# A change to a kernel

A Trainium2 kernel in raw Bass. Each change is traced through the code before it is run; then its result is given, and at the end why.

## The inputs

From the reference program:

~~~python
D_MODEL = 1024
BATCH = 1
SEQ = 512
DEPTH = 1
RET_HEADS = D_MODEL // 256
RET_QK_DIM = D_MODEL
RET_V_DIM = 2 * D_MODEL
RET_HEAD_QK = RET_QK_DIM // RET_HEADS
RET_HEAD_V = RET_V_DIM // RET_HEADS
RET_CHUNK = 128
ROPE_BASE = 10000.0
GN_EPS = 1e-5
CONV_DIM = D_MODEL
CONV_WIDTH = 31
LN_EPS = 1e-5
RMS_EPS = 1e-6
IN_SPLITS = (RET_QK_DIM, RET_QK_DIM, RET_V_DIM, RET_V_DIM, CONV_DIM, CONV_DIM, CONV_DIM, D_MODEL, D_MODEL)
IN_WIDTH = sum(IN_SPLITS)
MEM_LEN = 256
EPS = 1e-6
HEAD_DIM = 64
ATTN_WIDTH = D_MODEL // 2
ATTN_Q_HEADS = ATTN_WIDTH // HEAD_DIM
ATTN_KV_HEADS = 2
ATTN_REP = ATTN_Q_HEADS // ATTN_KV_HEADS
KV_WIDTH = ATTN_KV_HEADS * HEAD_DIM
WINDOW = 128
ATTN_BLOCK = 128
SGU_WIDTH = D_MODEL - ATTN_WIDTH
SGU_GROUP_DIM = 64
SGU_GROUPS = SGU_WIDTH // SGU_GROUP_DIM
SGU_CHUNK = 128
IN_WIDTH_2 = ATTN_WIDTH + 2 * KV_WIDTH + 2 * SGU_WIDTH
X_HEADS = 4
X_HEAD_DIM = D_MODEL // X_HEADS
N_GROUPS = 4
EXPERTS_PER_GROUP = 8
TOP_K = 2
MOE_BLOCK = 256
def setup_inputs(seed=0):
    out = dict(first_inputs(seed))
    for name, value in second_inputs(seed + 1).items():
        if name != "x":
            out[name + "_2"] = value
    return out
def setup_inputs(seed=0):
    import zlib
    import numpy as np
    out = dict(_drawn_inputs(seed))
    spreads = {}
    factors = {'conv_b': 4.25,
     'conv_ln_g': 4.19,
     'conv_ln_b': 8.0,
     'post_norm_g': 3.744,
     'q_norm_2': 2.953,
     'attn_sinks_2': 4.419,
     'sgu_norm_2': 4.14,
     'out_norm_sgu_2': 2.86,
     'norm_cross_2': 6.414,
     'norm_mem_2': 5.247,
     'cq_norm_2': 5.503,
     'ck_norm_2': 5.935,
     'norm_ffn_2': 8.0}
    for name, (base, spread) in spreads.items():
        noise = np.random.default_rng([zlib.crc32(name.encode()), seed]).standard_normal(out[name].shape)
        drawn = base * np.exp(spread * noise) if base else spread * noise
        out[name] = __import__('jax').numpy.asarray(drawn.astype(out[name].dtype))
    for name, factor in factors.items():
        out[name] = (out[name] * factor).astype(out[name].dtype)
    return out
~~~

## The kernel

This version passes the check below. Parts that the changes do not touch are left out, as marked.

~~~python
from contextlib import ExitStack
import concourse.bass as bass
import numpy as np
from concourse import mybir
P = 128
S = 512
D = 1024
MT = S // P
KT = D // P
HEADS, HQK, HV = 4, 256, 512
TAPS = 31
WIN_COLS = (1024, 1024, 2048, 2048, 1024, 1024, 1024, 1024, 1024)
OFF_Q, OFF_K, OFF_V, OFF_Z, OFF_UV, OFF_UG, OFF_ZC, OFF_GA, OFF_GB = [
    sum(WIN_COLS[:n]) for n in range(len(WIN_COLS))]
MEM, MM = 256, 2
AH, AD = 8, 64
XH, XD = 4, 256
GROUPS, PER_GROUP = 4, 8
# ... lines 19 to 32 left out
CONSTS = {}
# ... lines 34 to 67 left out
class Stage:
# ... lines 69 to 72 left out
    def place(self, k):
        return self.places[k]
    def before(self, k, i=0):
# ... lines 76 to 85 left out
        self.eng, self.sem, self.base, self.count = eng, sem, 0, 0
# ... lines 87 to 89 left out
    def wait(self, but=0):
        self.eng.wait_ge(self.sem, self.base + (self.count - but))
# ... lines 92 to 97 left out
def from_bank(first, uses):
    return [(first + k) % 8 for k in range(uses)]
# ... lines 100 to 103 left out
def head_banks(h):
    first, second = head_groups(h)
    ln = [("ln", (0, 3), 1)] if h == 0 else []
# ... lines 107 to 128 stand in the diff
CHUNK_PLAN = [
# ... lines 130 to 136 stand in the diff
def dense_pieces():
    first, chunk_of, ends = {}, [], {}
    def stage(name, per_chunk, last):
        first[name] = len(chunk_of)
        for j, n in enumerate(per_chunk):
            use = ("mix_rest", j - 3) if name == "mix" and j >= 3 else (name, j)
            chunk_of.extend((*use, k, k == n - 1) for k in range(n))
        ends.update({first[name] + p: fill for p, fill in last.items()})
    stage("conv", (2, 2, 1) * KT, {n: ("conv", n) for n in range(5 * KT)})
    stage("hq0", (4,), {3: ("hq0", 3)})
    for h in range(HEADS):
        more = h < HEADS - 1
        stage(f"head{h}", (4, 4, 4) if more else (4, 4),
              {3: (f"hv{h}", 3), 7: (f"hz{h}", 3)} | ({11: (f"hq{h + 1}", 3)} if more else {}))
# ... lines 151 to 156 stand in the diff
    return first, chunk_of, ends, used
PIECE, PIECE_CHUNK, PIECE_FILLS, PIECE_USES = dense_pieces()
# ... lines 159 to 163 left out
def build(nc, a, out):
    banks, chunks = stages(8, BANK_PLAN), stages(3, CHUNK_PLAN)
    ctx = ExitStack()
    with ctx:
        def sb(name, shape, dt=F32):
            return ctx.enter_context(nc.sbuf_tensor(name, shape, dt))
        def sem(name):
            return ctx.enter_context(nc.semaphore(name))
# ... lines 172 to 176 left out
        actT = act_parts[:, :].rearrange("p (h t n) -> p h t n", h=2, t=KT)
# ... lines 178 to 185 left out
        def cst(name, parts=P):
            lo, hi = CONSTS[name]
# ... lines 188 to 190 left out
        def carve(shape, at=None):
            n = int(np.prod(shape))
            lo = taken[0] if at is None else at
# ... lines 194 to 247 left out
        n_tok = carve([MT, D])
        sq_junk = carve([MT, 512])
        q_tok = carve([MT, 512])
        kv_tok = carve([MT, 256])
        u_tok = carve([MT, 512])
        g_tok = carve([MT, 512])
        attn_tok = carve([MT, 512])
# ... lines 255 to 260 left out
        sgu_junk = carve([512], at=2 * D + P + S + AD + AD + 512 + 8)
# ... lines 262 to 267 left out
        mem = carve([MM, D], at=0)
        memT = ring[:, 2, MM * D:MM * D + KT * MEM].rearrange("p (t n) -> p t n", t=KT)
        xv_tok = ring[:, 2, 0:MM * D].rearrange("p (m d) -> p m d", m=MM)
        xk_tok = carve([MM, D], at=MT * D + 7 * 1024)
        xkT = carve([KT, MEM], at=MT * D + 4 * D)
        taken[0] = MT * D + 10 * D
        cqn_row, ckn_row = carve([XD]), carve([XD])
        x_sq = carve([D])
        assert taken[0] <= ARENA - MT * D
        xq_tok = carve([MT, D], at=MT * D)
        xqT = carve([KT, S], at=0)
        xp_tok = carve([MT, XH, MEM], at=MT * D)
        xpT = carve([KT, S], at=MT * D + 6 * D)
# ... lines 281 to 327 left out
        ps = ctx.enter_context(nc.psum_tensor("ps", [P, 8, 512], F32))
        bank_filled = [sem(f"bank{b}_filled") for b in range(8)]
        bank_drained = [sem(f"bank{b}_drained") for b in range(8)]
        weights_landed = [sem(f"weights{s}_landed") for s in range(3)]
        weights_used = [sem(f"weights{s}_used") for s in range(3)]
# ... lines 333 to 351 left out
        ms_ready, rms_ready, x_ready = (sem(n) for n in ("ms_ready", "rms_ready", "x_ready"))
        x_rms_ready, in2_r_ready = sem("x_rms_ready"), sem("in2_r_ready")
        x_back, gains_in, x_tile_ready = sem("x_back"), sem("gains_in"), sem("x_tile_ready")
        row_ready, in2_ready, qk2_ready, qkT_ready = (sem(n) for n in (
            "rows_ready", "in2_ready", "qk2_ready", "qkT_ready"))
# ... lines 357 to 366 stand in the diff
        oh_ready, plan_col_ready, slot_oh_ready, plan_ready, slots_ready = (sem(n) for n in (
            "oh_ready", "plan_col_ready", "slot_oh_ready", "plan_ready", "slots_ready"))
# ... lines 369 to 383 left out
        st_ms, st_rms, st_r = mini(0, 32), mini(32, 32), mini(64, 32)
        bn6, mv, st_std = mini(96, 24), mini(120, 8), mini(128, 4)
        gn_r = mini(132, 4)
        mx, nmx, den = mini(136, 32), mini(168, 32), mini(200, 32)
# ... lines 388 to 396 left out
        mem_r = mini(478, MM)
# ... lines 398 to 400 left out
        in2_r = mini(508, MT)
        def tiles(w):
            return w.rearrange("(t p) n -> p t n", p=P)
# ... lines 404 to 419 left out
        def _(sp):
# ... lines 421 to 496 left out
            def project(stage, w, widths=None):
                at = 0
                for j, n in enumerate(widths or [512] * (w.shape[2] // 512)):
                    chunk(stage, j, lambda r: pair(r, w[:, :, at:at + n]))
                    at += n
            project("in2", tiles(a["w_in_2"]), (512, 256, 512, 512))
            sp.wait_ge(row_ready, MT)
            sp.dma_start(mem, a["mem_2"][0].rearrange("(m p) d -> p m d", p=P)).then_inc(mem_in, 16)
            sp.wait_ge(actT_ready, 6 * KT)
            for dst, v in ((qn_row, "q_norm_2"), (kn_row, "k_norm_2"), (sgun_row, "sgu_norm_2"), (sink_row, "attn_sinks_2")):
                sp.dma_start(dst, row(a[v]).partition_broadcast(P)).then_inc(gains_in, 16)
# ... lines 508 to 520 stand in the diff
                place, src = expert_place(j, odd), experts_w[j][bass.ds(expert, 1)].rearrange("o p n -> p (o n)")
                for n in range(2):
                    dst, half = place[:, n * 2048:(n + 1) * 2048], src[:, n * 2048:(n + 1) * 2048]
                    if used is not None:
                        sp.wait_ge(half_landed[2 * j + n], landed)
# ... lines 526 to 531 left out
                    sp.dma_start(dst, half).then_inc(half_landed[2 * j + n], 16)
            def ring_free(k):
                sp.wait_ge(weights_used[k], chunks["moe"].before(k))
# ... lines 535 to 539 left out
            sp.dma_start(wr[:, :, 0:GROUPS], tiles(a["w_router_group_2"])).then_inc(ffn_in, 16)
            for g in range(GROUPS):
                lo = 8 + g * PER_GROUP
                sp.dma_start(wr[:, :, lo:lo + PER_GROUP], tiles(a["w_router_expert_2"][g])).then_inc(ffn_in, 16)
# ... lines 544 to 553 left out
            sp.wait_ge(row_ready, 3 * MT)
            sp.dma_start(h3_rows.rearrange("(m p) d -> p m d", p=P), h3_tok).then_inc(h3_stored, 16)
            for m in range(MT):
                sp.wait_ge(bank_filled[banks["route"].place(m)], banks["route"].before(m) + 1)
# ... lines 558 to 581 left out
        def _(pe):
            def landed(stage, j, i=0):
                st = chunks[stage]
                pe.wait_ge(weights_landed[st.place(j)], (st.before(j, i) + 1) * 32)
                return ring[:, st.place(j), :]
            def bank(stage, k, i=0):
                st = banks[stage]
                n = st.before(k, i)
                if not (isinstance(n, int) and n == 0):
                    pe.wait_ge(bank_drained[st.place(k)], n)
                return ps[:, st.place(k), :]
            def filled(stage, k, last):
                last.then_inc(bank_filled[banks[stage].place(k)], 1)
# ... lines 595 to 598 left out
            def turn(stage, k, pieces, n=P, i=0):
                o = bank(stage, k, i)
                pe.nop().then_inc(settled, 1)
                for q, piece in enumerate(pieces):
                    rows = piece.shape[0]
                    f = int(np.prod(piece.shape[1:]))
                    mm = pe.transpose(o[0:f, q * n:q * n + rows], piece, ident[0:rows, 0:rows])
                filled(stage, k, mm)
            def project(stage, srcT, mtiles, widths, rows_wait=None):
                k = 0
                for j, n in enumerate(widths):
                    r = landed(stage, j)
                    w = r[:, 0:KT * n].rearrange("p (k n) -> p k n", k=KT)
                    for m in range(mtiles):
                        o = bank(stage, k)
                        mm = product(o[:, 0:n], [srcT[:, t, m * P:(m + 1) * P] for t in range(KT)],
                                     [w[:, t, :] for t in range(KT)])
                        mm.then_inc(bank_filled[banks[stage].place(k)], 1)
                        k += 1
            def split_product(o, lhs, rhs, start, stop):
                pe.matmul(o, lhs[1], rhs[0], start=start, stop=False)
                pe.matmul(o, lhs[0], rhs[1], start=False, stop=False)
                return pe.matmul(o, lhs[0], rhs[0], start=False, stop=stop)
            def hi_lo(v):
                return [v[:, h] for h in range(2)]
            def split(g):
                pe.wait_ge(dense_split, g + 1)
                return parts[:, g % 4]
            def piece_done(g, last):
                if g not in PIECE_FILLS:
                    last.then_inc(piece_used[g % 4], 1)
            def split_project(stage, widths, g, first_bank=0, ready=None, beside=None):
                k = first_bank
                for n in widths:
                    ks = 1024 // n
                    for q in range(KT // ks):
                        w = split(g).rearrange("p h (k n) -> p h k n", k=ks)
                        for m in range(MT):
                            o = bank(stage, k + m) if q == 0 else ps[:, banks[stage].place(k + m), :]
                            for c in range(ks):
                                t = q * ks + c
                                if ready is not None and k == first_bank and m == 0:
                                    pe.wait_ge(actT_ready, ready + t + 1)
                                mm = split_product(o[:, 0:n], hi_lo(actT[:, :, t, m * P:(m + 1) * P]),
                                                   hi_lo(w[:, :, c, :]), t == 0, t == KT - 1)
                            if q == KT // ks - 1:
                                filled(stage, k + m, mm)
                        piece_done(g, mm)
                        if beside is not None:
                            beside(q)
                        g += 1
                    k += MT
# ... lines 651 to 759 left out
            def turn_rows(stage, src, n):
                pe.wait_ge(row_ready, n * MT)
# ... lines 762 to 764 left out
            def scores(n):
# ... lines 766 to 773 left out
            def turn_qk(n):
# ... lines 775 to 778 left out
                if n == 1:
                    turn("qkT", 4, [kv_tok[:, m, 0:P] for m in range(MT)])
                    pe.wait_ge(mem_in, 16)
                for c in ((), (0, 1, 2), (3,), ())[n]:
                    turn("memT", c, [mem[:, m, (2 * c + q) * P:(2 * c + q + 1) * P] for q in range(2) for m in range(MM)])
            split_project("in2", (512, 256, 512), PIECE["in2"], ready=5 * KT)
            split_project("in2", (512,), PIECE["in2"] + 10, first_bank=3 * MT, beside=turn_qk)
            pe.wait_ge(qkT_ready, 5)
            scores(0)
# ... lines 788 to 802 stand in the diff
                o = bank("sgu", gp).rearrange("p (a c d) -> p a c d", a=2, c=MT)
                for c in range(2):
# ... lines 805 to 820 stand in the diff
                    pe.wait_ge(pT_ready, 4 * n + hd // 2 + 1)
                    halves = (0, 1) if n else (1,)
                    for w in halves:
                        mm = pe.matmul(o[:, hd * AD:(hd + 1) * AD], pT[:, 2 * hd + w, :],
# ... lines 825 to 831 stand in the diff
            for c in range(4):
                turn("xkT", c, [xk_tok[:, m, (2 * c + q) * P:(2 * c + q + 1) * P] for q in range(2) for m in range(MM)])
# ... lines 834 to 850 stand in the diff
                        hd = 2 * hp + c
# ... lines 852 to 864 stand in the diff
            pe.wait_ge(x_tile_ready, MT)
# ... lines 866 to 905 left out
            def up(stage, b, odd, i=0):
# ... lines 907 to 915 left out
                for n in range(2, 8):
# ... lines 917 to 920 left out
                    for c in range(2):
                        t = 2 * (n % 4) + c
                        half = slice(c * 512, (c + 1) * 512)
# ... lines 924 to 978 left out
        def _(act):
            own = Chain(act, act_own)
            def full(stage, k, i=0):
                st = banks[stage]
                act.wait_ge(bank_filled[st.place(k)], st.before(k, i) + 1)
                return ps[:, st.place(k), :]
            def drained(stage, k, ins):
                ins.then_inc(bank_drained[banks[stage].place(k)], 1)
            def release(stage, j):
                act.nop().then_inc(weights_used[chunks[stage].place(j)], 1)
            split_to = [0]
            def ahead(upto):
                for g in range(split_to[0], upto):
                    stage, j, k, _ = PIECE_CHUNK[g]
                    st = chunks[stage]
                    if k == 0:
                        act.wait_ge(weights_landed[st.place(j)], (st.before(j) + 1) * 32)
                    if g >= 4:
                        piece_released(act, g - 4)
                    act.copy(parts[:, g % 4, 0, :], ring[:, st.place(j), k * 1024:(k + 1) * 1024]).then_inc(dense_hi, 1)
                split_to[0] = max(upto, split_to[0])
            sets = [0]
            def roots(src, dst, eps_col, scale=1.0):
                sets[0] += 1
                act.wait_ge(ms_ready, sets[0])
                act.activation(dst, src, ACT.Sqrt, bias=eps[:, eps_col:eps_col + 1], scale=scale).then_inc(rms_ready, 1)
# ... lines 1005 to 1151 left out
            def take(stage, k, dst, func=ACT.Copy, done=None, n=512, mtiles=None, scale=None):
                o = full(stage, k)
                if mtiles and k % mtiles == mtiles - 1:
                    release(stage, k // mtiles)
                own(act.activation(dst, o[:, 0:n], func, **({} if scale is None else {"scale": scale})))
                own.wait()
                drained(stage, k, act.nop())
                if done is not None:
                    act.nop().then_inc(done, 1)
# ... lines 1161 to 1167 left out
            def x_squares(k):
                m = OUT_TILES[k]
                act.wait_ge(row_ready, k + 1)
                own(act.activation(squares, x[:, m, :], ACT.Square, accum_out=st_ms[:, MT + m:MT + m + 1]))
                own.wait()
                act.activation(st_rms[:, MT + m:MT + m + 1], st_ms[:, MT + m:MT + m + 1], ACT.Sqrt, bias=eps[:, 0:1],
                               scale=1.0 / D).then_inc(x_rms_ready, 1)
# ... lines 1175 to 1180 left out
            for k, m in enumerate(OUT_TILES):
                out_squares(MT + k, st_ms[:, m:m + 1])
                act.activation(st_rms[:, m:m + 1], st_ms[:, m:m + 1], ACT.Sqrt, bias=st_ms[:, 12 + m:13 + m],
                               scale=1.0 / D).then_inc(rms_ready, 1)
# ... lines 1185 to 1190 left out
            def take_turned():
                for r in range(4):
                    take("qkT", r, qT[:, r, :], done=qkT_ready)
                take("qkT", 4, kT[:, P:], done=qkT_ready)
                for c in range(4):
                    o = full("memT", c).rearrange("p (q n) -> p q n", q=2)
                    for q in range(2):
# ... lines 1198 to 1206 stand in the diff
                    ahead(PIECE["in2"] + in2_ahead[k])
                if k == 3 * MT:
                    take_turned()
                dst, n = ((q_tok, 512), (kv_tok, 256), (u_tok, 512), (g_tok, 512))[j]
                take("in2", k, dst[:, m, :], ACT.Gelu_apprx_tanh if j >= 2 else ACT.Copy, done=in2_ready, n=n,
                     scale=in2_r[:, m:m + 1])
# ... lines 1213 to 1235 stand in the diff
                    v = s_tok[n % 2][:, hd, :]
                    act.activation(v, v, ACT.Exp, bias=nmx[:, half + hd:half + hd + 1],
# ... lines 1238 to 1250 stand in the diff
            ahead(PIECE["xq"] + 2)
            for c in range(4):
                take("xkT", c, xkT[:, 2 * c:2 * c + 2, :].rearrange("p q n -> p (q n)"), done=xkT_ready)
            take_T("hqT", TAPS + 4)
# ... lines 1255 to 1287 stand in the diff
            def row_root(m):
                act.wait_ge(x_tile_ready, m + 1)
                own(act.activation(h3_tok[:, m, :], x[:, m, :], ACT.Square, accum_out=st_ms[:, m:m + 1]))
                own.wait()
                act.activation(st_rms[:, m:m + 1], st_ms[:, m:m + 1], ACT.Sqrt, bias=eps[:, 0:1], scale=1.0 / D).then_inc(rms_ready, 1)
# ... lines 1293 to 1301 left out
            def high(n, block, odd, used=None, ends=None):
# ... lines 1303 to 1308 left out
                act.copy(piece_parts(n)[:, 0, :], src[:, n % 4 * 1024:(n % 4 + 1) * 1024]).then_inc(piece_hi, 1)
# ... lines 1310 to 1320 left out
            def high_hidden(stage, i=0):
                o = full(stage, 3, i)
                act.copy(hidT[:, :, 0, :], o[:, 0:4 * SLOTS].rearrange("p (t n) -> p t n", t=4)).then_inc(hidT_hi, 1)
            def high_rows(stage, k, i=0):
                o = full(stage, k, i)
                act.copy(xg_rows, o[:, 0:KT // 2 * SLOTS].rearrange("p (t n) -> p t n", t=KT // 2)).then_inc(xg_rows_ready, 1)
                act.copy(xgT[:, :, 0, :], o.rearrange("p (t n) -> p t n", t=KT)).then_inc(xgT_hi, 1)
            def gate(stage, i=0):
                drained(stage, 1, act.activation(t_h[0:SLOTS, :], full(stage, 1, i)[0:SLOTS, :], ACT.Silu))
            def low_up(stage, i=0):
                act.copy(up_low[0:SLOTS, :], full(stage, 2, i)[SLOTS:2 * SLOTS, :]).then_inc(up_low_ready, 1)
# ... lines 1332 to 1370 left out
        def _(dve):
            own = Chain(dve, dve_own)
            def full(stage, k, i=0):
                st = banks[stage]
                dve.wait_ge(bank_filled[st.place(k)], st.before(k, i) + 1)
                return ps[:, st.place(k), :]
            def drained(stage, k, ins):
                ins.then_inc(bank_drained[banks[stage].place(k)], 1)
# ... lines 1379 to 1390 left out
            def reciprocals(lo, hi):
                sets[0] += 1
                dve.wait_ge(rms_ready, sets[0])
                own(dve.reciprocal(st_r[:, lo:hi], st_rms[:, lo:hi]))
                own.wait()
# ... lines 1396 to 1734 left out
            dve.nop().then_inc(vc_ready, 1)
            for c in range(2):
# ... lines 1737 to 1739 left out
                drained("sguw", c, dve.nop())
                dve.nop().then_inc(sguwT_ready, 1)
            def columns(v, n):
                lo = 16 * (n % 2)
# ... lines 1744 to 1763 left out
            for gp in range(4):
                o = full("sgu", gp).rearrange("p (a c d) -> p a c d", a=2, c=MT)
                for c in range(2):
                    g = 2 * gp + c
                    u = u_tok[:, :, g * AD:(g + 1) * AD]
                    own(dve.scalar_tensor_tensor(out=u, in0=o[:, c], scalar=sgub[:, g:g + 1], in1=u, op0=ALU.add, op1=ALU.mult))
                own.wait()
# ... lines 1771 to 1776 stand in the diff
                total, inv = columns(den, n)[0], columns(mx, n)[1]
                dve.wait_ge(sink_exp, n + 1)
                dve.wait_ge(p_ready, AH * (n + 1))
                own(dve.tensor_tensor(total, total, columns(nmx, n)[1], ALU.add))
                own.wait()
                own(dve.reciprocal(inv, total))
                for hp in range(4):
                    own(dve.tensor_copy(pT[:, 4 * hp:4 * hp + 4, :].rearrange("p a k -> p (a k)"), full(f"weights{n}", hp)))
# ... lines 1785 to 1805 stand in the diff
                    v = x[:, k % MT, (k // MT) * 512:(k // MT + 1) * 512]
# ... lines 1807 to 1810 left out
                    if tile_done is not None and k >= MT:
# ... lines 1812 to 1818 stand in the diff
            dve.nop().then_inc(ms_ready, 1)
            reciprocals(0, MM * XH)
            def scale_head(v, col, gain):
                own(dve.scalar_tensor_tensor(out=v, in0=v, scalar=st_r[:, col:col + 1], in1=gain, op0=ALU.mult, op1=ALU.mult))
# ... lines 1823 to 1826 left out
            dve.nop().then_inc(xk_ready, 1)
            add_out("out2", vc_ready)
            low_T("hqT", 8, TAPS + 4)
            mean_squares([x[:, m, :] for m in range(MT)], st_ms, x_sq)
            reciprocals(0, MT)
            own(dve.tensor_copy(in2_r, st_r[:, 0:MT]))
# ... lines 1833 to 1841 stand in the diff
                        own(dve.tensor_tensor_reduce(out=x_sq[:, k % 4 * XD:(k % 4 + 1) * XD], in0=v, in1=v, scale=1.0, scalar=0.0,
# ... lines 1843 to 1872 stand in the diff
            own(dve.memset(wr[:, :, GROUPS:8], 0.0))
            own.wait()
            own(dve.memset(no_group[:, GROUPS:8], -3.0e38))
            add_out("xout", x_tile_ready)
            dve.wait_ge(ffn_in, 16 * (2 + GROUPS))
            for m in range(MT):
# ... lines 1879 to 1884 left out
                dve.scalar_tensor_tensor(out=h3_tok[:, m, :], in0=x[:, m, :], scalar=st_r[:, m:m + 1], in1=ffn_row,
                                         op0=ALU.mult, op1=ALU.mult).then_inc(row_ready, 1)
# ... lines 1887 to 2018 left out
            moe = Chain(dve, dve_moe)
# ... lines 2020 to 2033 left out
                    moe(dve.tensor_tensor(y_blk[0:SLOTS, g * 512:(g + 1) * 512], full("moe", 4 + g, c)[0:SLOTS, :],
                                          y_low[0:SLOTS, g * 512:(g + 1) * 512], ALU.add))
# ... lines 2036 to 2039 left out
            def hidden(stage, b, i=0):
# ... lines 2041 to 2049 left out
                moe.wait()
# ... lines 2051 to 2088 left out
        def _(pool):
            own = Chain(pool, pool_own)
            split_to = [2]
            def lows(upto):
# ... lines 2093 to 2100 stand in the diff
                    if last:
                        pool.wait_ge(dense_split, g + 1)
                        pool.nop().then_inc(weights_used[st.place(j)], 1)
                split_to[0] = upto
# ... lines 2105 to 2117 left out
            for i in range(KT):
                lows(5 * i + 7)
                taps(i, 2, 5)
# ... lines 2121 to 2126 stand in the diff
            pairs = pool.snap(pool.value_load(n_pairs[0:1, 0:1], min_val=(EXPERTS - 1) // 2, max_val=(MAX_BLOCKS - 1) // 2))
            steps = pool.snap(pairs * 2 + 1)
# ... lines 2129 to 2145 left out
            def turned(stage, i=0):
                st = banks[stage]
                pool.wait_ge(bank_filled[st.place(0)], st.before(0, i))
# ... lines 2149 to 2181 left out
~~~

## The check

Each version is built for the chip and then run in the instruction-level simulator with its race detector on. The run must end, and the outputs must be finite and agree with the reference within bounds. A version can fail by a data race, a semaphore race, a deadlock, NaN or inf, wrong values, a read of memory that it has not written, or a refusal by the build. The simulator fills memory that was never written with NaN and refuses most reads of bytes that still belong to an earlier tile.

## Change 1, to the kernel above

~~~diff
--- before.py
+++ after.py
@@ -107,22 +107,20 @@
     qk = [(f"hq{h + 1}", first, 1)] if h < HEADS - 1 else []
     return [(f"hv{h}", first, 1), *ln, (f"hz{h}", second, 1), (f"hs{h}", first, 1), (f"ho{h}", second, 1), *qk,
             (f"ht{h}", second, 1)]
-MEMORY = (("xv", 0, 0), ("xv", 0, 1), ("xk", 0, 0), ("xk", 0, 1), ("xk", 1, 0), ("xk", 1, 1), ("xv_rest", 0, 0), ("xv_rest", 0, 1))
+MEMORY = (("xv", 0), ("xk", 0), ("xk", 1), ("xv_rest", 0))
 def attention_banks(n):
     more = n < MT - 1
-    return [*([(f"scores{n + 1}", (0, 1, 2, 3), 1)] if more else []), *([("mem1", (7,), 1)] if n == 0 else []),
-            (f"weights{n}", (4, 5, 6, 7), 1), *([(f"mem{n + 2}", (1,), 1)] if more else []), (f"attn{n + 1}", (0,), 1)]
+    return [*([(f"scores{n + 1}", (0, 1, 2, 3), 1)] if more else []), (f"weights{n}", (4, 5, 2, 3), 1), (f"attn{n + 1}", (4,), 1)]
 BANK_PLAN = [
     ("columns", 1, 1), ("hT", KT, 1), ("mod", (1,), 1), ("conv", [CONV_BANKS[(k + 1) % 6] for k in range(5 * KT)], 1), ("hq0", GROUP_A, 1),
     *[stage for h in range(HEADS) for stage in head_banks(h)],
     *[(f"mix{n}", GROUP_A + GROUP_B, 1) for n in range(2)], ("mix2", GROUP_A, 1), ("gate", GROUP_B[2:], 1), ("mix2b", GROUP_B, 1),
     ("out", GROUP_A + GROUP_B, 1),
-    ("h2T", KT, 1), ("in2", 16, 1), ("qkT", (0, 1, 2, 3, 0), 1), ("memT", (1, 2, 3, 0), 1), ("attn0", 4, 1), ("sguw", (6, 7), 1),
-    ("mem0", (5,), 1), ("sgu", (4, 6, 7, 5), 1), *[stage for n in range(MT) for stage in attention_banks(n)], ("mem5", (1,), 1),
+    ("h2T", KT, 1), ("in2", 16, 1), ("qkT", (0, 1, 2, 3, 0), 1), ("memT", (1, 2, 3, 0), 1), ("attn0", 4, 1), ("sguw", (4, 5), 1),
+    ("sgu", (4, 5, 2, 3), 1), *[(f"mem{j}", (6, 7), 1) for j in range(4)], *[stage for n in range(MT) for stage in attention_banks(n)],
     ("mixT", KT, 1), ("out2", 8, 1),
-    ("xkT", 4, 1), ("hqT", from_bank(4, KT), 1), ("xq", from_bank(5, 8), 1), ("xqT", (0, 1, 2, 3), 1),
-    ("mem6", (4,), 1), ("xqT_rest", (5, 6, 7, 0), 1),
-    ("xs", from_bank(1, 8), 1), ("mem7", (1,), 1), ("xpT", from_bank(2, 8), 1), ("xo", from_bank(1, 8), 1), ("xout", from_bank(2, 8), 1),
+    ("xkT", 4, 1), ("hqT", from_bank(4, KT), 1), ("xq", from_bank(5, 8), 1), ("xqT", (5, 6, 7, 0, 5, 6, 7, 0), 1),
+    ("xs", from_bank(1, 8), 1), ("xpT", from_bank(1, 8), 1), ("xo", from_bank(1, 8), 1), ("xout", from_bank(2, 8), 1),
     ("h3T", [4 + t % 4 for t in range(KT)], 1), ("route", 8, 1), ("moe0", (0,), 1), ("moe_first", 4, 1),
     ("moe", 6, 1),
 ]
@@ -130,7 +128,7 @@
     ("ada", 4, 1), ("conv", [(k + 1) % 3 for k in range(3 * KT)], 1), ("hq0", (1,), 1), *[(f"head{h}", (2, 0, 1), 1) for h in range(HEADS - 1)],
     (f"head{HEADS - 1}", (2, 0), 1),
     ("mix", (1, 2, 0), 1), ("gate", (1, 2), 1), ("mix_rest", (0, 1, 2), 1), ("out", 2, 1), ("in2", (2, 0, 1, 0), 1),
-    ("xv", (1,), 1), ("xk", (0, 1), 1), ("out2", (0, 1), 1), ("xq", (0, 1), 1), ("xv_rest", (0,), 1), ("xout", (1, 0), 1), ("moe", 3, 1),
+    ("xv", (1,), 1), ("xk", (0, 1), 1), ("xv_rest", (0,), 1), ("out2", (1, 0), 1), ("xq", (1, 0), 1), ("xout", (1, 0), 1), ("moe", 3, 1),
 ]
 def mix_use(n, k):
     return ("mix2b", k - 4) if n == 2 and k >= 4 else (f"mix{n}", k)
@@ -151,6 +149,9 @@
     stage("mix", (4,) * 6, {8 * n + 4 * j + 3: mix_use(n, 4 * j + 3) for n in range(3) for j in range(2)})
     stage("out", (4, 4), {3: ("out", 3), 7: ("out", 7)})
     stage("in2", (4, 2, 4, 4), {3: ("in2", 3), 5: ("in2", 7), 9: ("in2", 11), 13: ("in2", 15)})
+    stage("xv", (4,), {3: ("mem0", 1)})
+    stage("xk", (4, 4), {3: ("mem1", 1), 7: ("mem2", 1)})
+    stage("xv_rest", (4,), {3: ("mem3", 1)})
     for name in ("out2", "xq", "xout"):
         stage(name, (4, 4), {3: (name, 3), 7: (name, 7)})
     used = [sum(1 for p in range(g % 4, g + 1, 4) if p not in ends) for g in range(len(chunk_of))]
@@ -357,10 +358,10 @@
         smax_ready, p_ready, pT_ready = (sem(n) for n in ("smax_ready", "p_ready", "pT_ready"))
         sguw_in, sguwT_ready, vc_ready, actT_ready = (sem(n) for n in (
             "sguw_in", "sguwT_ready", "vc_ready", "actT_ready"))
-        mem_in, memT_ready, xkv_ready, xk_ready, xkT_ready = (sem(n) for n in (
-            "mem_in", "memT_ready", "xkv_ready", "xk_ready", "xkT_ready"))
-        xq_in, xq_ready, xqT_ready, xmax_ready, sink_exp, xp_ready, xpT_ready = (sem(n) for n in (
-            "xq_in", "xq_ready", "xqT_ready", "xmax_ready", "sink_exp", "xp_ready", "xpT_ready"))
+        mem_in, memT_hi, memT_ready, xkv_ready, xk_ready, xkT_ready = (sem(n) for n in (
+            "mem_in", "memT_hi_ready", "memT_ready", "xkv_ready", "xk_ready", "xkT_ready"))
+        xq_in, xqT_ready, xmax_ready, sink_exp, xexp_ready, xp_ready, xpT_ready = (sem(n) for n in (
+            "xq_in", "xqT_ready", "xmax_ready", "sink_exp", "xexp_ready", "xp_ready", "xpT_ready"))
         ffn_in, h3_stored, gate_in, gate_ready = (sem(n) for n in (
             "ffn_in", "h3_stored", "gate_in", "gate_ready"))
         h3T_even = sem("h3T_even_ready")
@@ -508,13 +509,13 @@
             sp.wait_ge(weights_used[2], chunks["moe"].before(2))
             sp.dma_start(sgu_w, a["sgu_w_2"].rearrange("g i j -> i g j")).then_inc(sguw_in, 16)
             project("xv", tiles(a["w_cv_2"])[:, :, 0:512])
-            for stage, w in (("xk", "w_ck_2"), ("out2", "w_out_2")):
-                project(stage, tiles(a[w]))
+            project("xk", tiles(a["w_ck_2"]))
+            project("xv_rest", tiles(a["w_cv_2"])[:, :, 512:])
+            project("out2", tiles(a["w_out_2"]))
             sp.wait_ge(actT_ready, 7 * KT)
             for dst, v in ((cqn_row, "cq_norm_2"), (ckn_row, "ck_norm_2")):
                 sp.dma_start(dst, row(a[v]).partition_broadcast(P)).then_inc(mem_in, 16)
             project("xq", tiles(a["w_cq_2"]))
-            project("xv_rest", tiles(a["w_cv_2"])[:, :, 512:])
             project("xout", tiles(a["w_co_2"]))
             experts_w = [a[n].rearrange("e (p t) f -> e p (t f)", p=P) for n in ("w1_2", "w3_2", "w2_2")]
             def expert_weights(j, expert, odd, landed=None, used=None):
@@ -788,15 +789,20 @@
             pe.wait_ge(sguw_in, 16)
             for c in range(2):
                 turn("sguw", c, [sgu_w[:, 4 * c + g, :] for g in range(4)])
-            def memory(u):
-                stage, j, m = MEMORY[u]
-                w = landed(stage, j).rearrange("p (k n) -> p k n", k=KT)
-                o = bank(f"mem{u}", 0)
-                for t in range(KT):
-                    pe.wait_ge(memT_ready, t + 1)
-                    mm = pe.matmul(o, memT[:, t, m * P:(m + 1) * P], w[:, t, :], start=t == 0, stop=t == KT - 1)
-                filled(f"mem{u}", 0, mm)
-            memory(0)
+            def memory(*pieces):
+                for u in pieces:
+                    j, q = u // 4, u % 4
+                    w = split(PIECE["xv"] + u).rearrange("p h (k n) -> p h k n", k=2)
+                    for m in range(MM):
+                        o = ps[:, banks[f"mem{j}"].place(m), :] if q else bank(f"mem{j}", m)
+                        for c in range(2):
+                            t = 2 * q + c
+                            pe.wait_ge(memT_ready, t + 1)
+                            mm = split_product(o, hi_lo(actT[:, :, t, m * P:(m + 1) * P]), hi_lo(w[:, :, c, :]), t == 0, t == KT - 1)
+                        if q == 3:
+                            filled(f"mem{j}", m, mm)
+                    piece_done(PIECE["xv"] + u, mm)
+            memory(0, 1, 2)
             pe.wait_ge(sguwT_ready, 2)
             pe.wait_ge(vc_ready, 1)
             for gp in range(4):
@@ -805,16 +811,16 @@
                     g = 2 * gp + c
                     mm = pe.matmul(o[:, c], sgu_wT[:, g, :], g_tok[:, :, g * AD:(g + 1) * AD], start=True, stop=True)
                 filled("sgu", gp, mm)
+            memory(3)
+            beside_scores, beside_weights = ((4, 5), (7,), (10, 11), ()), ((6,), (8, 9), (12,), (13,))
             for n in range(MT):
                 if n < MT - 1:
                     scores(n + 1)
-                if n == 0:
-                    memory(1)
+                memory(*beside_scores[n])
                 for hp in range(4):
                     pe.wait_ge(p_ready, AH * n + 2 * (hp + 1))
                     turn(f"weights{n}", hp, [s_tok[n % 2][:, 2 * hp + c, w * P:(w + 1) * P] for c in range(2) for w in range(2)])
-                if n < MT - 1:
-                    memory(n + 2)
+                memory(*beside_weights[n])
                 o = bank(f"attn{n + 1}", 0)
                 for hd in range(AH):
                     v = hd // 4
@@ -825,7 +831,7 @@
                                        kv_tok[:, n - 1 + w, P + v * AD:P + (v + 1) * AD],
                                        start=(w == halves[0]), stop=(w == 1))
                 filled(f"attn{n + 1}", 0, mm)
-            memory(5)
+            memory(14, 15)
             turn_rows("mixT", n_tok, 2)
             split_project("out2", (512, 512), PIECE["out2"], ready=6 * KT)
             pe.wait_ge(xk_ready, 1)
@@ -834,17 +840,11 @@
             pe.wait_ge(vc_ready, 1 + MT)
             for t in range(KT):
                 turn("hqT", t, [x[:, m, t * P:(t + 1) * P] for m in range(MT)])
-            split_project("xq", (512, 512), PIECE["xq"], ready=7 * KT)
-            for half, stage in enumerate(("xqT", "xqT_rest")):
-                pe.wait_ge(xq_ready, 1 + half)
-                for c in range(4):
-                    t = 4 * half + c
-                    turn(stage, c, [xq_tok[:, m, t * P:(t + 1) * P] for m in range(MT)])
-                if half == 0:
-                    memory(6)
-            pe.wait_ge(xkT_ready, 4)
-            pe.wait_ge(xqT_ready, KT)
-            for m in range(MT):
+            def turn_queries(half, m):
+                pe.wait_ge(xq_in, half * MT + m + 1)
+                turn("xqT", half * MT + m, [xq_tok[:, m, t * P:(t + 1) * P] for t in range(4 * half, 4 * half + 4)])
+            def memory_scores(m):
+                pe.wait_ge(xqT_ready, MT + m + 1)
                 for hp in range(2):
                     o = bank("xs", 2 * m + hp).rearrange("p (a k) -> p a k", a=2)
                     for c in range(2):
@@ -852,13 +852,24 @@
                         mm = product(o[:, c, :], [xqT[:, 2 * hd + q, m * P:(m + 1) * P] for q in range(2)],
                                      [xkT[:, 2 * hd + q, :] for q in range(2)])
                     filled("xs", 2 * m + hp, mm)
-            memory(7)
-            pe.wait_ge(xp_ready, MT * XH)
+            def turn_weights(m):
+                for hp in range(2):
+                    pe.wait_ge(xp_ready, m * XH + 2 * hp + 2)
+                    turn("xpT", 2 * m + hp, [xp_tok[:, m, 2 * hp + c, w * P:(w + 1) * P] for c in range(2) for w in range(2)])
+            split_project("xq", (512,), PIECE["xq"], ready=7 * KT)
+            split_project("xq", (512,), PIECE["xq"] + 4, first_bank=MT, beside=lambda q: turn_queries(0, q))
+            for m in range(MT):
+                turn_queries(1, m)
+            pe.wait_ge(xkT_ready, 4)
+            for m in range(MT):
+                memory_scores(m)
+                if m == MT - 2:
+                    turn_weights(0)
+            for m in range(1, MT):
+                turn_weights(m)
             pe.wait_ge(xkv_ready, 8)
-            for k in range(2 * XH):
-                turn("xpT", k, [xp_tok[:, m, k // 2, (k % 2) * P:(k % 2 + 1) * P] for m in range(MT)])
             for t in range(KT):
-                pe.wait_ge(xpT_ready, 2 * (t // 2 + 1))
+                pe.wait_ge(xpT_ready, 2 * MT - 1 + t // 4)
                 filled("xo", t, product(bank("xo", t), [xv_tok[:, w, t * P:(t + 1) * P] for w in range(MM)],
                                         [xpT[:, 2 * (t // 2) + w, :] for w in range(MM)]))
             split_project("xout", (512, 512), PIECE["xout"], ready=8 * KT)
@@ -1198,9 +1209,7 @@
                         own(act.activation(memT[:, 2 * c + q, :], o[:, q, :], ACT.Copy, scale=cols[:, 2 * c + q, TAPS + 5:TAPS + 6]))
                     own.wait()
                     drained("memT", c, act.nop())
-                    for q in range(2):
-                        act.nop().then_inc(memT_ready, 1)
-            in2_ahead = {0: 7, 4: 9, 8: 13, 12: 14}
+            in2_ahead = {0: 7, 4: 9, 8: 13, 12: 14, 13: 16, 14: 17}
             for k in range(16):
                 j, m = k // MT, k % MT
                 if k in in2_ahead:
@@ -1213,23 +1222,17 @@
                 if k in (MT - 1, 2 * MT - 1):
                     cnt_ = MT * (AH if k < MT else 2)
                     roots(st_ms[:, 0:cnt_], st_rms[:, 0:cnt_], 0, 1.0 / AD)
+            ahead(PIECE["xv"] + 4)
+            for t in range(0, KT, 2):
+                act.copy(actT[:, 0, t:t + 2, 0:MEM], memT[:, t:t + 2, :]).then_inc(memT_hi, 2)
             roots(st_ms[:, 0:MT + MM], st_rms[:, 0:MT + MM], 0, 1.0 / 512)
-            def memory(u):
-                stage, j, m = MEMORY[u]
-                half = 1 if stage == "xv_rest" else j
-                dst = (xk_tok if stage == "xk" else xv_tok)[:, m, half * 512:(half + 1) * 512]
-                o = full(f"mem{u}", 0)
-                if m == MM - 1:
-                    release(stage, j)
-                own(act.activation(dst, o, ACT.Copy, scale=mem_r[:, m:m + 1]))
-                own.wait()
-                drained(f"mem{u}", 0, act.nop())
-                act.nop().then_inc(xkv_ready, 1)
-            act.wait_ge(vc_ready, 1)
-            memory(0)
-            for n in range(MT):
-                if n == 1:
-                    memory(1)
+            def memory(j):
+                stage, half = MEMORY[j]
+                half = 1 if stage == "xv_rest" else half
+                for m in range(MM):
+                    dst = (xk_tok if stage == "xk" else xv_tok)[:, m, half * 512:(half + 1) * 512]
+                    take(f"mem{j}", m, dst, done=xkv_ready, scale=mem_r[:, m:m + 1])
+            def exps(n):
                 act.wait_ge(smax_ready, n + 1)
                 half = 16 * (n % 2)
                 for hd in range(AH):
@@ -1238,13 +1241,25 @@
                                    accum_out=den[:, half + hd:half + hd + 1]).then_inc(p_ready, 1)
                 sinkx = nmx[:, half + AH:half + 2 * AH]
                 act.activation(sinkx, sinkx, ACT.Exp).then_inc(sink_exp, 1)
-                if n == 0:
-                    roots(st_ms[:, MT:2 * MT], st_rms[:, MT:2 * MT], 0, 1.0 / 512)
-                else:
-                    memory(n + 1)
+            act.wait_ge(vc_ready, 1)
+            ahead(PIECE["xv"] + 7)
+            exps(0)
+            memory(0)
+            roots(st_ms[:, MT:2 * MT], st_rms[:, MT:2 * MT], 0, 1.0 / 512)
+            ahead(PIECE["xv"] + 9)
+            exps(1)
+            ahead(PIECE["xv"] + 11)
+            memory(1)
+            ahead(PIECE["xv"] + 12)
+            exps(2)
+            ahead(PIECE["xv"] + 15)
+            memory(2)
+            ahead(PIECE["xv"] + 16)
+            exps(3)
+            ahead(PIECE["out2"] + 2)
+            roots(st_ms[:, 0:MT], st_rms[:, 0:MT], 0, 1.0 / 512)
             ahead(PIECE["out2"] + 4)
-            roots(st_ms[:, 0:MT], st_rms[:, 0:MT], 0, 1.0 / 512)
-            memory(5)
+            memory(3)
             take_T("mixT", TAPS + 6)
             ahead(PIECE["out2"] + 8)
             roots(st_ms[:, 0:MM * XH], st_rms[:, 0:MM * XH], 0, 1.0 / XD)
@@ -1255,33 +1270,47 @@
             ahead(PIECE["xq"] + 4)
             roots(st_ms[:, 0:MT], st_rms[:, 0:MT], 0, 1.0 / D)
             act.wait_ge(in2_r_ready, 2)
-            for k in range(8):
-                if k % MT == 0:
-                    ahead(PIECE["xq"] + 7 + k)
-                take("xq", k, xq_tok[:, k % MT, (k // MT) * 512:(k // MT + 1) * 512], done=xq_in,
-                     scale=in2_r[:, k % MT:k % MT + 1])
-                if k % MT == MT - 1:
-                    lo = k // MT * 2 * MT
-                    roots(st_ms[:, lo:lo + 2 * MT], st_rms[:, lo:lo + 2 * MT], 0, 1.0 / XD)
-            for half, stage in enumerate(("xqT", "xqT_rest")):
-                for c in range(4):
-                    take(stage, c, xqT[:, 4 * half + c, :], done=xqT_ready)
-                if half == 0:
-                    memory(6)
-            for m in range(MT):
+            def take_queries(half):
+                ahead(PIECE["xq"] + 7 + MT * half)
+                for m in range(MT):
+                    take("xq", MT * half + m, xq_tok[:, m, half * 512:(half + 1) * 512], done=xq_in, scale=in2_r[:, m:m + 1])
+                ahead(PIECE["xq"] + 8)
+            def take_turned_queries(half):
+                for m in range(MT):
+                    o = full("xqT", MT * half + m).rearrange("p (t n) -> p t n", t=4)
+                    own(act.copy(xqT[:, 4 * half:4 * half + 4, m * P:(m + 1) * P], o))
+                    own.wait()
+                    drained("xqT", MT * half + m, act.nop())
+                    act.nop().then_inc(xqT_ready, 1)
+            def memory_exps(m):
                 for hp in range(2):
                     act.wait_ge(xmax_ready, 2 * m + hp + 1)
                     o = full("xs", 2 * m + hp).rearrange("p (a k) -> p a k", a=2)
                     for c in range(2):
                         hd = m * XH + 2 * hp + c
+                        r = 2 * MT * hp + 2 * m + c
                         own(act.activation(xp_tok[:, m, 2 * hp + c, :], o[:, c, :], ACT.Exp, bias=nmx[:, hd:hd + 1],
-                                           accum_out=den[:, hd:hd + 1]))
+                                           scale=st_r[:, r:r + 1], accum_out=den[:, hd:hd + 1]))
                     own.wait()
                     drained("xs", 2 * m + hp, act.nop())
-                act.nop().then_inc(xq_in, 1)
-            memory(7)
-            for k in range(8):
-                take("xpT", k, xpT[:, k, :], done=xpT_ready)
+                act.nop().then_inc(xexp_ready, 1)
+            def take_turned_weights(m):
+                for hp in range(2):
+                    o = full("xpT", 2 * m + hp).rearrange("p (k n) -> p k n", k=4)
+                    own(act.copy(xpT[:, 4 * hp:4 * hp + 4, m * P:(m + 1) * P], o))
+                    own.wait()
+                    drained("xpT", 2 * m + hp, act.nop())
+                    act.nop().then_inc(xpT_ready, 1)
+            for half in range(2):
+                take_queries(half)
+                take_turned_queries(half)
+            roots(st_ms[:, 0:4 * MT], st_rms[:, 0:4 * MT], 0, 1.0 / XD)
+            for m in range(MT):
+                memory_exps(m)
+                if m == MT - 2:
+                    take_turned_weights(0)
+            for m in range(1, MT):
+                take_turned_weights(m)
             take_T("xo", None)
             ahead(PIECE["xout"] + 8)
             own(act.activation(table_col, eps[:, 0:1], ACT.Sqrt))
@@ -1771,6 +1800,9 @@
                 drained("sgu", gp, dve.nop())
             mean_squares([u_tok[:, m, :] for m in range(MT)], st_ms[:, MT:2 * MT], sgu_junk)
             reciprocals(MT, 2 * MT)
+            def sgu_rows():
+                for m in range(MT):
+                    own(dve.tensor_scalar(n_tok[:, m, 512:], u_tok[:, m, :], st_r[:, MT + m:MT + m + 1], None, ALU.mult))
             for n in range(MT):
                 if n < MT - 1:
                     window_max(n + 1)
@@ -1785,21 +1817,20 @@
                     own.wait()
                     drained(f"weights{n}", hp, dve.nop())
                     dve.nop().then_inc(pT_ready, 1)
+                if n == MT - 1:
+                    sgu_rows()
                 o = full(f"attn{n + 1}", 0).rearrange("p (h d) -> p h d", d=AD)
                 own(dve.tensor_tensor(attn_tok[:, n, :].rearrange("p (h d) -> p h d", d=AD), o,
                                       inv.unsqueeze(2).to_broadcast([P, AH, AD]), ALU.mult))
                 own.wait()
                 drained(f"attn{n + 1}", 0, dve.nop())
-                own(dve.tensor_tensor_reduce(out=sgu_junk, in0=attn_tok[:, n, :], in1=attn_tok[:, n, :], scale=1.0, scalar=0.0,
+                own(dve.tensor_tensor_reduce(out=sgu_junk if n < MT - 1 else sq_junk[:, 0, :], in0=attn_tok[:, n, :], in1=attn_tok[:, n, :], scale=1.0, scalar=0.0,
                                              op0=ALU.mult, op1=ALU.add, accum_out=st_ms[:, n:n + 1]))
                 own.wait()
             dve.nop().then_inc(ms_ready, 1)
             reciprocals(0, MT)
             for m in range(MT):
-                own(dve.tensor_scalar(n_tok[:, m, 0:512], attn_tok[:, m, :], st_r[:, m:m + 1], None, ALU.mult))
-            own.wait()
-            for m in range(MT):
-                dve.tensor_scalar(n_tok[:, m, 512:], u_tok[:, m, :], st_r[:, MT + m:MT + m + 1], None, ALU.mult).then_inc(row_ready, 1)
+                dve.tensor_scalar(n_tok[:, m, 0:512], attn_tok[:, m, :], st_r[:, m:m + 1], None, ALU.mult).then_inc(row_ready, 1)
             low_T("mixT", 7, TAPS + 6)
             def add_out(stage, tile_done=None):
                 for k in range(8):
@@ -1812,7 +1843,7 @@
                         dve.nop().then_inc(tile_done, 1)
                 dve.nop().then_inc(x_ready, 1)
             dve.wait_ge(mem_in, 48)
-            own(dve.tensor_scalar(cqn_row, cqn_row, XD ** -0.5, None, ALU.mult))
+            own(dve.scalar_tensor_tensor(out=ckn_row, in0=cqn_row, scalar=XD ** -0.5, in1=ckn_row, op0=ALU.mult, op1=ALU.mult))
             dve.wait_ge(xkv_ready, 6)
             for m in range(MM):
                 head_squares(xk_tok[:, m, :], XH, XD, st_ms[:, XH * m:XH * (m + 1)], x_sq)
@@ -1833,9 +1864,9 @@
             own.wait()
             dve.nop().then_inc(in2_r_ready, 1)
             for half in range(2):
-                dve.wait_ge(xq_in, MT * (half + 1))
                 lo = half * 2 * MT
                 for m in range(MT):
+                    dve.wait_ge(xq_in, MT * half + m + 1)
                     for c in range(2):
                         v = xq_tok[:, m, (2 * half + c) * XD:(2 * half + c + 1) * XD]
                         k = 2 * m + c
@@ -1843,30 +1874,30 @@
                                                      op0=ALU.mult, op1=ALU.add, accum_out=st_ms[:, lo + k:lo + k + 1]))
                     if m % 2:
                         own.wait()
-                dve.nop().then_inc(ms_ready, 1)
-                reciprocals(lo, lo + 2 * MT)
-                for m in range(MT):
-                    for c in range(2):
-                        hd = 2 * half + c
-                        scale_head(xq_tok[:, m, hd * XD:(hd + 1) * XD], lo + 2 * m + c, cqn_row)
-                own.wait()
-                dve.nop().then_inc(xq_ready, 1)
-            for m in range(MT):
+            dve.nop().then_inc(ms_ready, 1)
+            reciprocals(0, 4 * MT)
+            def memory_max(m):
                 for hp in range(2):
-                    hd = m * XH + 2 * hp
+                    hd, r = m * XH + 2 * hp, 2 * MT * hp + 2 * m
                     o = full("xs", 2 * m + hp).rearrange("p (a k) -> p a k", a=2)
                     own(dve.tensor_reduce(mx[:, hd:hd + 2], o, AX.X, ALU.max))
                     own.wait()
-                    own(dve.tensor_scalar(nmx[:, hd:hd + 2], mx[:, hd:hd + 2], -1.0, None, ALU.mult))
+                    own(dve.scalar_tensor_tensor(out=nmx[:, hd:hd + 2], in0=mx[:, hd:hd + 2], scalar=-1.0, in1=st_r[:, r:r + 2],
+                                                 op0=ALU.mult, op1=ALU.mult))
                     own.wait()
                     dve.nop().then_inc(xmax_ready, 1)
-            for m in range(MT):
-                dve.wait_ge(xq_in, 8 + m + 1)
+            def memory_weights(m):
+                dve.wait_ge(xexp_ready, m + 1)
                 own(dve.reciprocal(mx[:, m * XH:(m + 1) * XH], den[:, m * XH:(m + 1) * XH]))
                 own.wait()
                 for hd in range(XH):
                     v = xp_tok[:, m, hd, :]
                     dve.tensor_scalar(v, v, mx[:, m * XH + hd:m * XH + hd + 1], None, ALU.mult).then_inc(xp_ready, 1)
+            for m in range(MT):
+                memory_max(m)
+                if m:
+                    memory_weights(m - 1)
+            memory_weights(MT - 1)
             low_T("xo", 9, None)
             full("xout", 0)
             own(dve.memset(no_group, 0.0))
@@ -2093,8 +2124,6 @@
                 for g in range(split_to[0], upto):
                     stage, j, k, last = PIECE_CHUNK[g]
                     st = chunks[stage]
-                    if g == PIECE["out2"]:
-                        pool.wait_ge(pT_ready, 4 * (MT - 1) + 1)
                     pool.wait_ge(dense_hi, g + 1)
                     pool.tensor_tensor(parts[:, g % 4, 1, :], ring[:, st.place(j), k * 1024:(k + 1) * 1024],
                                        parts[:, g % 4, 0, :].bitcast(F32), ALU.subtract).then_inc(dense_split, 1)
@@ -2121,6 +2150,13 @@
                 lows(5 * i + 8)
                 taps(i, 5, POOL_TAPS)
                 lows(5 * i + 9)
+            lows(PIECE["xv"] + 2)
+            for lo, hi in ((0, 2), (2, 4), (4, KT)):
+                pool.wait_ge(memT_hi, hi)
+                pool.tensor_tensor(actT[:, 1, lo:hi, 0:MEM], memT[:, lo:hi, :], actT[:, 0, lo:hi, 0:MEM].bitcast(F32),
+                                   ALU.subtract).then_inc(memT_ready, hi - lo)
+                if hi == 4:
+                    lows(PIECE["xv"] + 3)
             lows(len(PIECE_CHUNK))
             pool.wait_ge(h3_stored, 16)
             pool.wait_ge(plan_ready, 1)
~~~

### Trace

1. The diff, in order.
- `MEMORY` becomes four stages; `mem0..3` each use banks (6, 7). `sguw` takes (4,5), `sgu` (4,5,2,3), `weights{n}` (4,5,2,3), `attn{n+1}` bank 4. `xqT` and `xpT` get new banks.
- Chunks: xv 1; xk 0,1; xv_rest 0; out2, xq and xout (1,0).
- Pieces: 16 new ones (xv, xk, xv_rest) with fills `("mem0",1)`..`("mem3",1)`.
- Semaphores: `memT_hi`, `xexp_ready` added; `xq_ready` gone.
- SP: xv_rest loads before out2.
- PE: `memory(*pieces)` is a split product from `actT`; queries and weights are turned per m.
- ACT: hi copy of memT into `actT`, new `ahead` schedule, per-m copies, `scale=st_r` in the exponentials.
- DVE: `sgu_rows`, new junk target, merged key gain, one root set for the queries.
- Pool: `pT_ready` wait removed; low part of memT added.

2. Pieces and chunks. A chunk is KT*512 = 4096 values, four pieces of 1024, so piece q holds t=2q,2q+1; `t = 2 * q + c` agrees. Sixteen pieces keep `g % 4` for later stages. SP order (xv, xk, xv_rest, out2) equals the plan order in slots 0 and 1. ACT's `release` in the old memory code is gone; Pool's `if last:` increments `weights_used` for these chunks instead. Slot 2 gets no new use, so `chunks["moe"].before(2)` is unchanged.

3. Is `actT` free when ACT writes columns 0:MEM? ACT has taken in2 k=15, whose `full` waits for the last in2 fill; matmuls complete in program order, so every in2 read is over. memT itself was closed by `own.wait()` in `take_turned`. Pool waits `memT_hi` 2, 4, 8 and raises `memT_ready` to 2, 4, 8. PE waits t+1 = 1..8; t=4 needs 5 and is met by 8. The mixT fill comes after `memory(14, 15)` on PE, so the later overwrite is ordered.

4. Increments of 2 and 4 on compute instructions. Is that legal? The Trainium skill's overview lists compute semaphores as incrementing by 1; it gives no refusal text. No printed compute increment in the passing code is larger than 1. The counts are consistent with one writer per semaphore, but legality is not closed by a printed line and stays a small risk.

5. Start of the pipeline. At k=13 `ahead(in2+16)` needs piece in2+11 released. `take_turned` at k=12 already waited for turns issued beside later pieces; PE does not depend on k=13. xv's landing needs slot 1 from in2 chunk 2, released by Pool, and SP's printed waits before it do not depend on k=13. `ahead(xv+4)` needs in2+13, the in2 15 fill. Pool does pieces xv, xv+1, then the memT lows with xv+2 between; PE piece 2 needs t=4,5, which the third low supplies. No cycle.

6. Attention, n=0. PE: scores(0) in banks 0..3, sguw 4,5 after in2 k=12,13 drain, pieces 0..2 in 6,7 after k=14,15 drain, sgu in 4,5,2,3, piece 3. sgu on 2,3 needs the first scores drained. The hunk at 1771 shows no `window_max(0)` between the sgu loop and `for n`, so that call sits before the sgu loop. ACT: `ahead(xv+7)` needs piece 2; exps(0); memory(0) needs piece 3; then the roots DVE waits for. Nothing in that list needs window_max(1).

7. Middle and last. `ahead(xv+9)` needs piece 4, run after scores(1); piece 4 needs mem0 drained, already done. `ahead(xv+11)` needs piece 6, after weights0, which needs exps(0) and window_max(1). memory(1) needs piece 7, after scores(2), which needs weights0 drained on 2,3. `ahead(xv+15)` needs piece 10, after scores(3), after exps(1). exps(3), then `ahead(out2+2)` needs piece 13, after weights3; the roots need attn4, after piece 13; `ahead(out2+4)` needs 14 and 15, after attn4, whose hi parts came with `ahead(xv+15)` and `ahead(xv+16)`. The chain ends.

8. Bank order. Bank 4: sguw, sgu, weights0, attn1, weights1, attn2; bank 2: scores0, sgu, scores1, weights0, scores2. PE issues in that order and DVE drains each. Banks 6,7 hold only mem0..3, drained by ACT. Partial sums stay alone in their banks, so no start clears another group's bits.

9. `sgu_rows` early. Is `n_tok[:, m, 512:]` free at n=3? If n_tok starts the arena, g_tok is 11264..13312, equal to xk_tok, and n_tok[3] high (3584..4096) overlaps sgu_junk (3336..3848). The last junk write moves to `sq_junk[:, 0, :]`, so that overlap is avoided. Scores(3) is complete before the weights3 copies, so kT and qT reads are over. Only pT, kv_tok and v reads of attn4 remain. The lines that place pT and s_tok are left out; whether pT shares the area cannot be settled. sq_junk is written only after attn4 is filled, when PE has read all of s_tok and pT.

10. xk_tok on g_tok: ACT writes it after mem1's fill, later on PE than the sgu matmuls. `xkv_ready` is 2, 4, 6, 8; DVE waits 6, covering both xk halves, and PE waits 8. The removed Pool wait guarded pieces from out2; parts reuse is still guarded by `piece_released` before the hi write.

11. Queries. k 0..3 fill banks 5,6,7,0; the second half accumulates in 1..4 while `turn_queries(0, q)` uses 5,6,7,0 after ACT drains them. ACT takes the first half, its turns, then the second half: no cycle. `xqT_ready` reaches 5..8 for half 1, and the wait is MT+m+1. xp_tok lies on xq_tok; PE's reads end before `memory_scores`, and DVE's squares end before `ms_ready`, which ACT's roots await.

12. Arithmetic. Raw q times (cqn·ckn·XD^-0.5·k) needs only the positive row scale r. st_r index is 8·hp+2m+c, the squares' own index. nmx = -mx·r, and exp uses scale r: the same softmax. `own.wait()` separates mx and nmx from readers. The roots are one set on each side.

13. Weights. xs banks 1,2|3,4|5,6|7,0; xpT 0,1 in 1,2 after ACT drained m=0. PE's turn of m=0 precedes scores(3); it needs DVE weights(0), issued after max(1): no cycle. xpT index 4hp+2c+w equals 2·hd+w. Waits 7 and 8: the seventh increment is m=3, hp=0, covering indices 0..3; the eighth covers 4..7. xpT (10240..14336) ends where cqn_row begins.

14. Weighing. No certain fault follows from the printed lines. The riskiest new access is the write of memT's parts into `actT`, closed by the in2 15 fill before it and `memT_ready` after it. Open are the unseen placement of pT against the early `sgu_rows` (a data race if shared) and the increments of 2 and 4 (a refusal). The forecast is a pass.

Verdict before the run: it passes the check (chance of passing: 77 in 100).

### Result

The version passed the check. It also gave the right result on a Trainium2 chip.

## Why change 1 passed

A near version deadlocked:

~~~text
DeadlockException: Deadlock detected!
simulate(): machine quiescent with 50 timeline(s) still parked — deadlock:
  core 0 I-10743: parked on SemWait { wait: SyncWait { sync_type: semaphore, id: 191, ant_name: Some("xq_in"), wait_mode: sem_ge_imm, wait_value: Some(5), wait_reg: None }, receive_overhead_ns: 7 }
  core 0 I-12066: parked on SemWait { wait: SyncWait { sync_type: semaphore, id: 147, ant_name: Some("dense_hi_ready"), wait_mode: sem_ge_imm, wait_value: Some(166), wait_reg: None }, receive_overhead_ns: 35 }
[cut]
~~~

From that version to this one:

~~~diff
--- before.py
+++ after.py
@@ -1275,4 +1275,5 @@
                 for m in range(MT):
                     take("xq", MT * half + m, xq_tok[:, m, half * 512:(half + 1) * 512], done=xq_in, scale=in2_r[:, m:m + 1])
+                ahead(PIECE["xq"] + 8)
             def take_turned_queries(half):
                 for m in range(MT):
~~~

The tightest point is the second half of the queries. PE issues `turn_queries(0, q)` beside piece `PIECE["xq"] + 4 + q`, so the turn for m=3 follows piece xq+7. ACT's `take_turned_queries(0)` waits for that turn. For half 0, `ahead(PIECE["xq"] + 7 + MT * half)` splits only up to xq+6; the added `ahead(PIECE["xq"] + 8)` splits xq+7 before ACT waits. Its own slot wait is for xq+3, which ends the fill ("xq", 3) that ACT has just taken.

Recount of pieces: 40 conv, 4 hq0, 44 heads, 24 mix, 8 out, 14 in2, 16 memory and 8 out2 make 158 = `PIECE["xq"]`. Piece xq+7 is 165, and Pool waits for `dense_hi` to reach 166, exactly the parked value in the message. The other parked wait, `xq_in` at 5, is likely DVE's `MT * half + m + 1` for half 1, m=0: ACT never reached the second half. So ACT waits for PE's last turn, PE for piece 165, Pool for ACT's hi copy. The ACT and PE waits are cut from the message; their part comes from the code.

The deciding rule comes from the code: a copy that PE needs before a turn must be issued by ACT before ACT waits for that turn. In half 1 the added call does nothing, since `split_to` is already past it.

The trace in hindsight. The forecast was right. Step 11 dealt with the decisive place but closed it with "no cycle" from the order of takes and turns alone. It never counted that `ahead(PIECE["xq"] + 7)` stops at xq+6, nor named `ahead(PIECE["xq"] + 8)`, which makes the statement true. Step 7 did such a count for the memory pieces, and it holds. Step 6 inferred the place of `window_max(0)`, and step 9 left the placement of `pT` open, both on left-out lines. The pass shows that the increments of 2 and 4 doubted in step 4 are accepted by the build, and the chip run gave the right result with them. The simulator run reported no race for the early `sgu_rows`.

To carry over. When transposes are interleaved beside split weight pieces and one engine both makes the pieces and takes the transposes, check that its look-ahead covers the last piece issued before each transpose it waits for. Compare exact piece indices rather than only the order of the stages.
